# A change to a kernel

A Trainium2 kernel in Tile. Each change is traced through the code before it is run; then its result is given, and at the end why.

## The inputs

From the reference program:

~~~python
D_MODEL = 1024
BATCH = 1
SEQ = 512
DEPTH = 1
CHUNK = 64
Q_BLOCK = 128
D_A = D_MODEL // 2
N_A = 64
H_A = D_A // N_A
LORA_W = max(32, int(round(1.8 * D_A ** 0.5 / 32)) * 32)
LORA_A = max(32, int(round(1.8 * D_A ** 0.5 / 32)) * 32)
LORA_G = max(32, int(round(0.6 * D_A ** 0.8 / 32)) * 32)
LNX_EPS = 64e-5
D_B = D_MODEL // 2
HD_B = 64
H_B = D_B // HD_B
D_FF = ((8 * D_MODEL // 3 + 255) // 256) * 256
RMS_EPS = 1e-6
SHIFT_COLS = 3 * D_A + LORA_W + LORA_A + LORA_G
FOX_COLS = 3 * D_B + H_B
IN_COLS = SHIFT_COLS + FOX_COLS + 2 * D_MODEL
kernel_name = "rwkv7_fox_gated_macaron_block"
_drawn_inputs = setup_inputs
def setup_inputs(seed: int = 0) -> dict:
    key = jax.random.key(seed)
    ks = jax.random.split(key, 28)
    L = DEPTH
    f32 = jnp.float32
    def nrm(k, shape, scale):
        return jax.random.normal(k, shape, f32) * scale
    def gain(k, shape):
        return 1.0 + 0.05 * jax.random.normal(k, shape, f32)
    return {
        "x": nrm(ks[0], (BATCH, SEQ, D_MODEL), 1.0),
        "ffn1_norm": gain(ks[1], (L, D_MODEL)),
        "ffn1_w1": nrm(ks[2], (L, D_MODEL, D_FF), D_MODEL ** -0.5),
        "ffn1_w3": nrm(ks[3], (L, D_MODEL, D_FF), D_MODEL ** -0.5),
        "ffn1_w2": nrm(ks[4], (L, D_FF, D_MODEL), D_FF ** -0.5),
        "mix_norm": gain(ks[5], (L, D_MODEL)),
        "w_in": nrm(ks[6], (L, D_MODEL, IN_COLS), D_MODEL ** -0.5),
        "shift_mu": jax.random.uniform(ks[7], (L, SHIFT_COLS), f32),
        "rwkv_w0": jax.random.uniform(ks[8], (L, D_A), f32, -6.5, -1.5),
        "rwkv_w_up": nrm(ks[9], (L, LORA_W, D_A), 0.5 * LORA_W ** -0.5),
        "rwkv_a0": nrm(ks[10], (L, D_A), 0.1),
        "rwkv_a_up": nrm(ks[11], (L, LORA_A, D_A), LORA_A ** -0.5),
        "rwkv_g_up": nrm(ks[12], (L, LORA_G, D_A), LORA_G ** -0.5),
        "rwkv_k_k": 0.85 + 0.05 * jax.random.normal(ks[13], (L, D_A), f32),
        "rwkv_k_a": gain(ks[14], (L, D_A)),
        "rwkv_r_k": nrm(ks[15], (L, H_A, N_A), 0.1),
        "rwkv_lnx_g": gain(ks[16], (L, D_A)),
        "rwkv_lnx_b": nrm(ks[17], (L, D_A), 0.02),
        "rwkv_proj": nrm(ks[18], (L, D_A, D_MODEL), D_A ** -0.5),
        "fox_f_bias": 2.0 + 0.5 * jax.random.normal(ks[19], (L, H_B), f32),
        "fox_q_norm": gain(ks[20], (L, HD_B)),
        "fox_k_norm": gain(ks[21], (L, HD_B)),
        "fox_proj": nrm(ks[22], (L, D_B, D_MODEL), D_B ** -0.5),
        "w_out": nrm(ks[23], (L, D_MODEL, D_MODEL), D_MODEL ** -0.5),
        "ffn2_norm": gain(ks[24], (L, D_MODEL)),
        "ffn2_w1": nrm(ks[25], (L, D_MODEL, D_FF), D_MODEL ** -0.5),
        "ffn2_w3": nrm(ks[26], (L, D_MODEL, D_FF), D_MODEL ** -0.5),
        "ffn2_w2": nrm(ks[27], (L, D_FF, D_MODEL), D_FF ** -0.5),
        "final_norm": gain(jax.random.fold_in(key, 99), (D_MODEL,)),
    }
def setup_inputs(seed=0):
    import zlib
    import numpy as np
    out = dict(_drawn_inputs(seed))
    spreads = {}
    factors = {'rwkv_w_up': 8.0,
     'rwkv_a0': 5.371,
     'rwkv_k_k': 4.188,
     'rwkv_k_a': 3.855,
     'rwkv_lnx_g': 4.191,
     'rwkv_lnx_b': 8.0,
     'fox_q_norm': 7.86,
     'fox_k_norm': 8.0,
     'ffn2_norm': 3.047}
    for name, (base, spread) in spreads.items():
        noise = np.random.default_rng([zlib.crc32(name.encode()), seed]).standard_normal(out[name].shape)
        drawn = base * np.exp(spread * noise) if base else spread * noise
        out[name] = __import__('jax').numpy.asarray(drawn.astype(out[name].dtype))
    for name, factor in factors.items():
        out[name] = (out[name] * factor).astype(out[name].dtype)
    return out
~~~

## The kernel

This version passes the check below. Parts that the changes do not touch are left out, as marked.

~~~python
import math
from contextlib import ExitStack
import concourse.bass as bass
import concourse.tile as tile
from concourse import mybir
from concourse.masks import make_identity
from concourse._compat import with_exitstack
F32 = mybir.dt.float32
F32R = mybir.dt.float32r
BF16 = mybir.dt.bfloat16
AF = mybir.ActivationFunctionType
ALU = mybir.AluOpType
AX = mybir.AxisListType
PSUM = bass.MemoryType.PSUM
DRAM = bass.MemoryType.DRAM
P = 128
# ... lines 17 to 22 left out
NP = DA // P
C = 32
NC = T // C
# ... lines 26 to 49 left out
):
    nc = tc.nc
    class Queued:
        def __init__(q, eng, on=True):
            q.eng, q.last, q.on = eng, None, on
        def __getattr__(q, name):
            do = getattr(q.eng, name)
            def call(*a, **kw):
                with tc.issue_after(q.last.ins) if q.last else ExitStack():
# ... lines 59 to 66 left out
    cp = ctx.enter_context(tc.tile_pool(name="cp", bufs=1))
# ... lines 68 to 71 left out
    pr = ctx.enter_context(tc.tile_pool(name="pr", bufs=3, space=PSUM))
    pf = ctx.enter_context(tc.tile_pool(name="pf", bufs=3, space=PSUM))
    dp = ctx.enter_context(tc.tile_pool(name="dp", bufs=1, space=DRAM))
    def bank(name, pool_=None):
# ... lines 76 to 98 left out
    gmask = cp.tile([P, 2, C], F32, name="gmask")
# ... lines 100 to 210 left out
    class Norm:
# ... lines 212 to 249 left out
        def cols(s, ps, whi, wlo, m, holes=(), ks=range(KD), begin=True, end=True):
            mms = []
            for k in ks:
                with tc.issue_after(holes.pop(0).ins) if holes else ExitStack():
                    mms.append(mm3(ps, whi[:, k, 0:m], wlo[:, k, 0:m], s.hi[k][:], s.lo[k][:],
                                   begin and k == ks[0], end and k == ks[-1]))
            return mms
# ... lines 257 to 263 left out
    for _ in range(5):
        pe.matmul(warm[:, 0:P], ones, ones, start=True, stop=True)
    gtp = bank("gtp", pr)
# ... lines 267 to 269 left out
    with tc.tile_pool(name="x0", bufs=1) as x0:
# ... lines 271 to 287 left out
        def turn(c):
            xps[c] = bank("xtp", (pr, pf)[c % 2])
# ... lines 290 to 305 left out
        def w_hi(i, h):
            k = slice(*HEAD[h])
            qact.copy(fhi[i][:, k], fraw[i][:, k])
        def w_lo(i, h):
            k = slice(*HEAD[h])
# ... lines 311 to 324 left out
        def fill(n):
            for _ in range(n):
# ... lines 327 to 388 left out
    q0, q1, q2 = slice(0, 32), slice(32, 64), slice(64, 96)
    def masks():
        pool.memset(gmask[:], 1.0)
        for b in range(4):
            for j, strict in ((0, ALU.is_gt), (1, ALU.is_ge)):
                v = gmask[b * 32:(b + 1) * 32, j, :]
# ... lines 395 to 429 left out
    KH, TH, LO, HI = KF // 2, T // 2, slice(0, D // 2), slice(D // 2, D)
    BLOCKS, EARLY = (KF - 2) // 4, 2
    class Seven:
# ... lines 433 to 449 left out
        def four(s, g):
            with tc.issue_after(s.summed.ins):
                dve.tensor_tensor(s.lo[g][:, :, TH:], s.hi[g][:, :, 0:TH], s.e[g], op=ALU.add)
        def three(s, g):
            with tc.issue_after(s.summed.ins):
# ... lines 455 to 464 left out
        def load(s, n, g):
# ... lines 466 to 469 left out
            else:
                with tc.issue_after(loads[-1].ins):
# ... lines 472 to 482 left out
        def run(s):
            tc.keep_in_program_order(act.preload_act_table_set("natural_log_exp_and_others"))
            X, Y, Z, V = s.banks
            def mm(ps, n, i, k, fresh, cols=slice(0, T)):
# ... lines 487 to 553 left out
    class Wide:
        def __init__(s, hp, kind, nrm, w1, w3, w2, quads, residual, C=None):
# ... lines 556 to 559 left out
            s.A, s.B, s.C = [four("ca"), four("cd")], four("cb"), C or four("cc")
# ... lines 561 to 585 left out
        def plain(s, to, src):
            with tc.issue_after(loads[-1].ins):
# ... lines 588 to 623 left out
        def places(s):
            def two(tag, n):
                return [wp.tile([P, 2, T], F32R, tag=tag, name="s" + tag, bufs=n)[:] for _ in range(n)]
            raws, his, los = two("raw", 3), two("whi", 2), two("wlo", 2)
            s.ring = [(raws[0], raws[1]), (raws[2], s.extra[:]), (his[0], los[0]), (his[1], los[1])]
        def spots(s):
            P0, P1, P2 = [[bank(f"P{n}{i}", q_) for i in range(2)] for n, q_ in enumerate((pm, pf, pr))]
            P3 = [bank("P30", pf), bank("P31", pr)]
# ... lines 632 to 665 left out
        def turn(s, fs, half):
            u = s.u[half]
            for f in fs:
                for i in range(2):
                    b = 2 * half + i
                    pe.transpose(s.turns[f][:, b * P:(b + 1) * P], u[:, i, f * P:(f + 1) * P], ident[:])
            for f in fs:
                cols = slice(half * TH, (half + 1) * TH)
# ... lines 674 to 764 left out
        def blocks(s, pa, pb, more):
# ... lines 766 to 783 left out
            for m, (b, n) in enumerate(s.order):
# ... lines 785 to 791 left out
                for h in range(2):
                    wh, wl = s.ring[(2 * m + h) % 4]
                    for i in range(2):
                        for k in range(2):
                            c = slice(i * P, (i + 1) * P)
# ... lines 797 to 834 left out
            sv.slots.append(tuple(tmp("g5", (P, 1, T), F32R)[:] for _ in range(2)))
# ... lines 836 to 840 left out
    class Middle(Seven):
        PARTED = LO, None
        def turn(s, c, bs, ps, behind):
            with tc.issue_after(behind.ins):
# ... lines 845 to 868 left out
    def tail(s, behind):
# ... lines 870 to 873 left out
        with tc.issue_after(s.parts[0].ins):
# ... lines 875 to 883 left out
    def spread_root(dg, behind):
        ps = bank("rows", pr)
        with tc.issue_after(behind.ins):
# ... lines 887 to 896 left out
    C1 = [op.tile([P, 2, T], F32, name=f"cc{h}")[:] for h in range(2)]
    sums = [op.tile([P, NB], F32, name=f"ss{i}") for i in range(2)]
    with tc.tile_pool(name="hp", bufs=1) as hp:
# ... lines 900 to 905 left out
        wide.ssum, pa, pb = bank("ssum", pr), bank("pa", pr), bank("pb", pf)
# ... lines 907 to 928 left out
    with ExitStack() as mx:
        rp = mx.enter_context(tc.tile_pool(name="rp", bufs=1))
        sctx = ExitStack()
        sp = sctx.enter_context(tc.tile_pool(name="sp", bufs=1))
        G = [[sp.tile([P, NC, 2, C], F32, name=f"G{p}{q}", tag=f"G{p}{q}") for q in range(2)] for p in range(NP)]
        BKs = [sp.tile([P, NC, 2, C], F32, name=f"BK{p}", tag=f"BK{p}") for p in range(NP)]
# ... lines 935 to 955 left out
        mms = mix.cols(psa[0:72, :], *wa, 72, [seven1.turned] * 2, ks=(4, 5), end=False)
        tail(seven1, mms[-1])
        mms = mix.cols(psa[0:72, :], *wa, 72, [seven1.turned] * 2, ks=(6, 7), begin=False, end=False)
        mms = mix.cols(psg[0:96, :], *wg, 96, [mms[-1]] * 4, ks=range(4, KD), end=False)
        mms = mix.cols(psa[0:72, :], *wa, 72, [mms[-1]] * 4, ks=range(4), begin=False)
        mms = mix.cols(psg[0:96, :], *wg, 96, [mms[-1]] * 4, ks=range(4), begin=False)
        with tc.issue_after(seven1.parts[0].ins), tc.issue_after(seven1.parts[1].ins):
            diag = root(rc[:])
        spread_root(diag, mms[1])
# ... lines 965 to 996 left out
        act.on, act.last = True, None
        ready[2 * DA] = load_w(win(2 * DA), KD, P)
        lw, lx = [codes[:, i] for i in range(2)]
        act.copy(lw[q0], la[q0, :])
        act.copy(lw[q2], la[q0, :])
        dve.tensor_tensor(lw[q1], la[q0, :], f32(lw[q0]), op=ALU.subtract)
        act.copy(lx[q1], la[q1, :])
        act.copy(lx[q0], la[q1, :])
        dve.tensor_tensor(lx[q2], la[q1, :], f32(lx[q1]), op=ALU.subtract)
        act.on = False
        zslots = [h for g in G[3] for h in (g[:, 0:8], g[:, 8:16])] + [BKs[3][:, 0:8], BKs[3][:, 8:16]]
        zslots = [h.rearrange("p c a t -> p (c a t)") for h in zslots] + spare[0:2]
        spread = []
        for o, c0, mu in ((spare[2], DA, 4), (spare[3], 0, 0)):
            ps = bank("pk", pf)
            spread = mix.cols(ps[:], *ready.pop(c0), P)
            shifted(o, normed(ps), P, PAR_MU + mu)
        za = []
        for p in range(NP):
            za.append((zslots[2 * p], zslots[2 * p + 1]))
            for i, (w_, x_, par0, o) in enumerate(((uw, lw, PAR_W0, zslots[2 * p]), (ux, lx, PAR_A0, zslots[2 * p + 1]))):
                ps = bank("pz", (pr, pf)[i])
                with tc.issue_after(spread[2 * p + i].ins):
                    pe.matmul(ps[:], w_[0:96, p * P:(p + 1) * P], x_[0:96, :], start=True, stop=True)
                tc.keep_in_program_order(act.activation(o, ps[:], AF.Sigmoid, bias=pc(par0 + p)))
        logs = tc.keep_in_program_order(act.preload_act_table_set("natural_log_exp_and_others"))
        xctx.close()
        fctx = ExitStack()
        vtp = fctx.enter_context(tc.tile_pool(name="vtp", bufs=1, side="right"))
        pctx = ExitStack()
        t2 = pctx.enter_context(tc.tile_pool(name="t2", bufs=1, side="right"))
        cmask = t2.tile([P, T], F32, name="cmask")
        pool.memset(cmask[:], 1.0)
        pool.memset(cmask[:].rearrange("p (c t) -> p c t", t=C)[:, :, 0:1], 0.0)
        PC = rp.tile([P, NP, NC], F32, name="PC")
        Ld = dp.tile([P, C, C], F32, name="Ld")
        Td = dp.tile([P, C, C], F32, name="Td")
        V4 = rp.tile([P, NP, T], F32, name="V4", tag="V4")
        vs = [V4[:, p] for p in range(NP)]
        bsave = dp.tile([NP, P, T], F32, name="bsave")
        ch = lambda t: t[:].rearrange("p (c t) -> p c t", t=C)
        alt = {"Pi": Tall[:, 0:T], "kk": Tall[:, T:2 * T], "Pp": Tall[:, 2 * T:2 * T + NC * (C + 1)]}
        def prep(name, p, n=T):
            if p % 2 == 0:
                return alt[name]
            t = t2.tile([P, n], F32, name=name, tag=name)
            return t[:]
        def work(name, dt=F32):
            late = name in ("kka", "rk", "bon")
            return t2.tile([P, T], dt, name=name, tag="sb" if late else "sa", bufs=3 if late else 5)
        def column(c0, p, o, mu):
            ps = bank("pk")
            mms = mix.cols(ps[:], *(ready.pop(c0 + p * P, None) or load_w(win(c0 + p * P), KD, P)), P)
            u = t2.tile([P, T], F32, name="u", tag="u", bufs=3)
            dve.tensor_tensor(u[:], ps[:], mix.rstd[:], op=ALU.mult)
            shifted(o, u, P, PAR_MU + mu + p)
            return mms
        gsave = dp.tile([2 * KD, P, T], F32, name="gsave")
        class Columns:
            def __init__(s, name, at):
                s.ps = bank(name)
                s.w = load_w(win(at), KD, P)
            def go(s, ks=range(KD), behind=()):
                s.mms = mix.cols(s.ps[:], *s.w, P, [behind] if behind else [], ks, ks[0] == 0, ks[-1] == KD - 1)
                return s.mms[-1]
        class Gate(Columns):
            def __init__(s, m):
                s.m = m
                super().__init__("pgt", COL_GA + m * P)
            def out(s, plain=False):
                g = xp.tile([P, T], F32, tag="acc", name="gs", bufs=2)
                if plain:
                    dve.tensor_copy(g[:], s.ps[:])
                elif s.m < NP:
                    dve.tensor_tensor(g[:], s.ps[:], mix.rstd[:], op=ALU.mult)
                else:
                    act.copy(g[:], s.ps[:])
                nc.gpsimd.dma_start(gsave[s.m], g[:])
        def plain_gate(m):
            gate = Gate(m)
            gate.go()
# ... lines 1078 to 1083 stand in the diff
            else:
                k, r = [t2.tile([P, T], F32, name=f"{n}{p}")[:] for n in "kr"]
            v = vs[p]
            cz, a = za[p]
            BK = BKs[p]
            if p:
                column(DA, p, k, 4)
            kk = prep("kk", p)
            act.activation(kk[:], k[:], AF.Copy, scale=pc(PAR_KK + p))
            sq = work("ksq")
            act.activation(sq[:], kk[:], AF.Square)
            hi, lo = work("khi", F32R), work("klo", F32R)
            split(hi[:], lo[:], sq[:])
            t = work("kt")
            act.activation(t[:], a[:], AF.Identity, bias=nka[:, p:p + 1], scale=pc(PAR_KA + p))
            dve.scalar_tensor_tensor(k[:], t[:], 1.0, k[:], op0=ALU.add, op1=ALU.mult)
            with tc.issue_after(after[-1].ins) if after else ExitStack():
                dve.tensor_tensor_scan(cz[:], cmask[:], cz[:], initial=0.0, op0=ALU.mult, op1=ALU.add)
            Pp = prep("Pp", p, NC * (C + 1)).rearrange("p (c t) -> p c t", t=C + 1)
            pool.memset(Pp[:, :, 0:1], 1.0)
            Pi = prep("Pi", p)
            with tc.issue_after(logs.ins):
                act.activation(Pi[:], cz[:], AF.Exp, scale=DEC)
                act.activation(Pp[:, :, 1:C + 1], ch(cz), AF.Exp, scale=-DEC)
            pool.tensor_copy(PC[:, p, :], Pp[:, :, C])
            after.append(dve.tensor_tensor(BK[:, :, 1, :], ch(k), ch(Pi), op=ALU.mult))
            mms = column(0, p, r, 0) if p else spread
            ps = bank("pn", pf)
            with tc.issue_after(mms[2].ins):
                pe.matmul(ps[:], bonesr[:], hi[:], start=True, stop=False)
                pe.matmul(ps[:], bonesr[:], lo[:], start=False, stop=True)
            rn = work("krn")
            act.activation(rn[:], ps[:], AF.Relu, bias=tiny[:, 1:2])
            with tc.issue_after(logs.ins):
                act.activation(rn[:], rn[:], AF.Ln, bias=tiny[:, 0:1])
            act.activation(rn[:], rn[:], AF.Exp, scale=-0.5)
            dve.tensor_tensor(kk[:], kk[:], rn[:], op=ALU.mult)
            ka = work("kka")
            dve.tensor_tensor(ka[:], kk[:], a[:], op=ALU.mult)
            dve.tensor_tensor(BK[:, :, 0, :], ch(ka), ch(Pi), op=ALU.mult)
            for q in range(2):
                s = slice(q * 64, (q + 1) * 64)
                dve.scalar_tensor_tensor(G[p][q][s, :, 0, :], ch(kk)[s], -1.0, Pp[s, :, 0:C],
                                         op0=ALU.mult, op1=ALU.mult)
            for q in range(2):
                s = slice(q * 64, (q + 1) * 64)
# ... lines 1130 to 1154 stand in the diff
                nc.gpsimd.dma_start(Ld[un:un + NC].rearrange("c s t -> s c t"), G[p][q][r0:r0 + C, :, 0, :])
                pool.memset(G[p][q][r0:r0 + C, :, 0, :], 0.0)
            rk = work("rk")
            dve.scalar_tensor_tensor(rk[:], r[:], pc(PAR_RK + p), k[:], op0=ALU.mult, op1=ALU.mult)
            ps = bank("pn", pr)
            hi, lo = work("rhi", F32R), work("rlo", F32R)
            split(hi[:], lo[:], rk[:])
            with tc.issue_after(gm.ins):
                pe.matmul(ps[:], bonesr[:], hi[:], start=True, stop=False)
                pe.matmul(ps[:], bonesr[:], lo[:], start=False, stop=True)
            bon = work("bon")
            dve.tensor_tensor(bon[:], ps[:], v[:], op=ALU.mult)
            act.activation(bon[:], bon[:], AF.Identity, bias=pc(PAR_LB + p))
            nc.sync.dma_start(bsave[p], bon[:])
        for p in range(NP):
            step(p)
        pctx.close()
        t2 = fctx.enter_context(tc.tile_pool(name="fx", bufs=1, side="right"))
        Lu = Ls[:].rearrange("p a b -> p (a b)").rearrange("p (s t) -> p s t", t=C)
        nc.gpsimd.dma_start(Lu, Ld[:])
        pool.memset(Tall[:], 0.0)
        TT = t2.tile([P, 2 * T], F32, tag="pt", name="TT")
        pool.memset(TT[:], 0.0)
        pool.memset(TT[:, 0:C * C:C + 1], 1.0)
        TT = TT[:].rearrange("p (a b) -> p a b", b=C)
        prod = t2.tile([P, C * C // 4], F32, name="prod", tag="tr", bufs=2)
        for t in range(C - 1):
            n, m = t + 1, C - 1 - t
            pv = prod[:, 0:n * m].rearrange("p (a b) -> p a b", b=m)
            dve.tensor_tensor(pv, TT[:, 0:n, t:t + 1].broadcast_to([P, n, m]),
                              Lu[:, t, n:C].unsqueeze(1).broadcast_to([P, n, m]), op=ALU.mult)
            inv = dve.tensor_tensor(TT[:, 0:n, n:C], TT[:, 0:n, n:C], pv, op=ALU.add)
        tw = nc.scalar.dma_start(Td[:], TT)
        Tb = Tall[:].rearrange("p (a c t) -> p a c t", a=2, c=NC)
        tv = Td[:].rearrange("(q i u) s t -> q i s u t", q=2, i=2)
        for i in range(2):
            for q in range(2):
                o = i * 64 + q * C
                nc.gpsimd.dma_start(
# ... lines 1194 to 1201 stand in the diff
                c0, s.par0 = ((COL_Q, PAR_Q), (COL_KF, PAR_K))[n]
                s.o = t2.tile([P, T], F32, name=f"qk{c0}{p}", tag=f"qk{c0}{p}")
                s.at = c0 + p * P
            def weights(s):
                super().__init__("pq", s.at)
            def load(s):
                s.weights()
                s.go()
            def out(s):
                dve.tensor_tensor(s.o[:], s.ps[:], mix.rstd[:], op=ALU.mult)
            def high(s):
                s.hi = s.part(0) if s.part else tmp("shi", dt=F32R)
                act.copy(s.hi[:], s.sq[:])
            def square(s):
                s.sq = tmp("qsq")
                act.activation(s.sq[:], s.o[:], AF.Square)
            def sum(s, behind=None):
                lo = s.part(1) if s.part else tmp("slo", dt=F32R)
                dve.tensor_tensor(lo[:], s.sq[:], f32(s.hi[:]), op=ALU.subtract)
                s.ps = bank("pq2", pf)
                with tc.issue_after(behind.ins) if behind else ExitStack():
                    for i, part in enumerate((s.hi, lo)):
                        last = pe.matmul(s.ps[:], bonesr[:], part[:], start=i == 0, stop=i == 1)
                return last
            def log(s):
                s.rn = tmp("qrn")
                act.activation(s.rn[:], s.ps[:], AF.Ln, bias=epsr[:, 0:1], scale=1.0 / 64)
            def root(s):
                qks["last"] = act.activation(s.rn[:], s.rn[:], AF.Exp, scale=-0.5)
            def scale(s):
                dve.scalar_tensor_tensor(s.o[:], s.o[:], pc(s.par0), s.rn[:], op0=ALU.mult, op1=ALU.mult)
        def each(rows, *names):
            for name in names:
                for r in rows:
                    getattr(r, name)()
        qks = {}
        vw = [load_w([(0, W[k0 * P:(k0 + 2) * P, COL_VF:COL_VF + 512])], 2, 512, dve) for k0 in range(0, KD, 2)]
        vt = []
        vps = [bank(f"pv{b}", q_) for b, q_ in zip(range(NB), (pm, pm, pf, pf))]
        for kg, (wh, wl) in enumerate(vw):
            for b in range(NB):
                bs = slice(b * P, (b + 1) * P)
                for k in range(2):
                    kk = kg * 2 + k
                    mm3(vps[b][:], mix.hi[kk][:, bs], mix.lo[kk][:, bs], wh[:, k, :], wl[:, k, :],
                        kk == 0, kk == KD - 1)
        for b in range(NB):
            o = vtp.tile([P, T], F32, name=f"vt{b}", tag=f"vt{b}")
            act.activation(o[:], vps[b][:], AF.Copy, scale=rc[:, b:b + 1])
            vt.append(o)
        plain_gate(NP)
        plain_gate(NP + 1)
        FR = slice(64, 72)
        nf = t2.tile([P, T], F32, name="nf", tag="tr", bufs=2)
        act.activation(nf[FR, :], fz[FR, :], AF.Abs)
        act.activation(nf[FR, :], nf[FR, :], AF.Exp, scale=-1.0)
        act.activation(nf[FR, :], nf[FR, :], AF.Ln, bias=onec[FR, 0:1])
        klc = [t2.tile([P, T], F32R, name=f"klc{q}", tag=f"klc{q}") for q in range(2)]
        for q in range(2):
            pool.memset(f32(klc[q][:]), 0.0)
        rows = [Rows(p, n) for p in range(2) for n in range(2)]
        a0, b0, a1, b1 = rows
        for r in (a0, b0):
            r.load()
            act.copy(r.o[:], r.ps[:])
        a1.load()
        b1.weights()
        at = b1.go(range(2))
        written(True)
        dve.last, pe.last = inv, at
        for r in (a0, b0):
            dve.tensor_tensor(r.o[:], r.o[:], mix.rstd[:], op=ALU.mult)
        dve.scalar_tensor_tensor(nf[FR, :], fz[FR, :], 0.0, nf[FR, :], op0=ALU.min, op1=ALU.subtract)
        a0.square()
        a0.high()
        b0.square()
        dve.tensor_tensor_scan(fz[FR, :], ones[FR, 0:1].broadcast_to([8, T]), nf[FR, :], initial=0.0, op0=ALU.mult, op1=ALU.subtract)
        at = b1.go(range(2, 5), a0.sum(at))
        a1.out()
        b0.high()
        ahead = Gate(NP + 2)
        at = b1.go(range(5, 7), b0.sum(at))
# ... lines 1284 to 1299 left out
        at = ahead.go(range(7))
# ... lines 1301 to 1308 left out
        for q in range(2):
            pool.memset(Rs[0][half(q), :, q, :], 0.0)
            for i in range(4):
                o = (1 - q) * 64
                pool.memset(Rs[i][o:o + 32, :, q, :], 0.0)
                pool.tensor_copy(Ds[i][half(q), :, q, :],
                                 ident[half(q), half(q)].unsqueeze(1).broadcast_to([64, NP, 64]))
        plan = Plan(dict(PE=3.5, DVE=1.9), pr=3, pf=2, pm=1, w=1, raw=3, t=4, gs=2, tr=2, Xs=2)
# ... lines 1317 to 1323 left out
        def turn_v(c):
            Y["vp"] = vp = pr.tile([P, NP, 2, 64], F32, tag="b", name="vp")
            for p in range(NP):
                pe.transpose(vp[0:64, p].rearrange("p a b -> p (a b)"), vs[p][:, c * C:(c + 2) * C], ident[:])
        def turn_b(c):
            Y["bp"] = bp = pr.tile([P, NP, 2, 64], F32, tag="b", name="bp")
# ... lines 1330 to 1336 left out
        def copy_b(c, j):
            for q in range(2):
                act.copy(Ds[(c + j) % 4][half(1 - q), :, q, :], Y["bp"][half(j), :, q, :])
        def stage(c, *behind):
            v = op("PE", 0.44, on(turn_v, c), *behind, rank=SIDE, takes=["pr"], kind="t")
            v = [op("ACT", 0.74, on(copy_v, c, j), v, rank=SCAN, frees=["pr"] * j) for j in range(2)]
            b = op("PE", 0.44, on(turn_b, c), *behind, rank=SIDE, takes=["pr"], kind="t")
            b = [op("ACT", 0.74, on(copy_b, c, j), b, rank=SCAN, frees=["pr"] * j) for j in range(2)]
            for j in range(2):
                staged[c + j] = v[j], b[j]
        def product_x(c):
            Y["x"] = xps = pr.tile([P, 2, 64], F32, tag="b", name="xps")
            for p, q in ((3, 1), (1, 1), (3, 0), (1, 0), (2, 1), (0, 1), (2, 0), (0, 0)):
                o = (p // 2) * 64 + q * C
                pe.matmul(xps[o:o + C, p % 2, :], G[p][q][:, c, 0, :], Rs[c % 4][:, p, q, :], start=True, stop=True,
# ... lines 1352 to 1355 left out
        def product_u(c):
            Y["u"] = ups = pr.tile([P, 2, 64], F32, tag="b", name="ups")
            for p in (0, 2, 1, 3):
                h = half(p // 2)
# ... lines 1360 to 1365 left out
        def products_sy(c):
            R, Dt = Rs[c % 4], Ds[c % 4]
            if c + 1 < NC:
                Y["s"] = sps = pr.tile([P, NP, 64], F32, tag="b", name="sps")
                for p in range(NP)[::-1]:
                    for q in range(2):
                        for i in range(2):
                            o, m = q * 64 + i * C, slice(i * C, (i + 1) * C)
                            pe.matmul(sps[o:o + C, p, :], Dt[:, p, q, m], R[:, p, q, :], start=True, stop=True,
                                      tile_position=(0, o))
            Y["y", c] = yps = pr.tile([P, 2, 64], F32, tag="b", name="yps")
            for q in range(2):
                for p in range(NP)[::-1]:
                    pe.matmul(yps[p * C:(p + 1) * C, q, :], G[p][q][:, c, 1, :], R[:, p, q, :], start=True, stop=True,
# ... lines 1380 to 1382 left out
        def turn_y(c):
            Y["yt", c] = yt = pr.tile([P, 4, NP, C], F32, tag="b", name="yt")
# ... lines 1385 to 1389 left out
        def scale_s(c):
            for q in range(2):
                dve.tensor_tensor(Rs[(c + 1) % 4][half(q), :, q, :], Y["s"][half(q)],
                                  PC[half(q), :, c:c + 1].broadcast_to([64, NP, 64]), op=ALU.mult)
# ... lines 1394 to 1398 left out
        for c in range(NC):
            more = c + 1 < NC
            e = op("PE", 0.22, on(product_x, c), *staged[c], *states.get(c, [begin]), rank=SCAN, takes=["pr"], kind="m")
            e = op("DVE", 0.22, copy_x, e, rank=SCAN, takes=["Xs"], frees=["pr"])
            e = op("PE", 0.24, on(product_u, c), e, rank=SCAN, takes=["pr"], frees=["Xs"], kind="u")
            e = op("ACT", 1.07, on(copy_u, c), e, rank=SCAN, frees=["pr"])
            e = chunk[c] = op("PE", 0.69 if more else 0.23, on(products_sy, c), e, rank=SCAN, takes=["pr"] * (1 + more), kind="m")
            if more:
                states[c + 1] = [op("DVE", 0.86, on(scale_s, c), e, rank=SCAN, frees=["pr"])]
            read_y.append(op("ACT", 0.27, on(copy_y, c), e, rank=SIDE, frees=["pr"]))
            if c % 2 == 0 and c + 2 < NC:
                stage(c + 2, e)
            if c % 4 == 3:
                e = op("PE", 0.44, on(turn_y, c - 3), *read_y[-4:], rank=SIDE, takes=["pr"], kind="t")
                op("ACT", 0.59, on(copy_yt, c - 3), e, rank=SIDE, frees=["pr"])
# ... lines 1414 to 1487 left out
        class Pair:
# ... lines 1489 to 1491 left out
            def split_q(s, q, n):
                h_ = half(q)
# ... lines 1494 to 1496 left out
            def split_k(s, q, n):
                h_, g_, kb = half(q), half(1 - q), s.kb
# ... lines 1499 to 1504 left out
                elif n == 2:
                    dve.tensor_copy(qb[q][g_, :], sel[g_, h:h + 1].broadcast_to([64, T]))
# ... lines 1507 to 1520 left out
        class Block:
# ... lines 1522 to 1526 left out
            def logits(s, q):
                s.lp[q] = pf.tile([P, T], F32, tag="b", name="lp")
                for b in s.bl:
                    n, bs = (b + 1) * P, slice(b * P, (b + 1) * P)
# ... lines 1531 to 1533 left out
            def of(s, q, b):
                mx = s.pair.mx[q]
                return slice(s.at[b], s.at[b] + (b + 1) * P), mx[:, b:b + 1], mx[:, NB + b:NB + b + 1]
            def maximum(s, q, b):
                if s.pair.mx is None:
                    s.pair.mx = [tp.tile([P, 2 * NB], F32, tag=f"mx{i}", name=f"mx{i}", bufs=2) for i in range(2)]
                n, top, _ = s.of(q, b)
# ... lines 1541 to 1546 left out
            def divide(s, q):
                sums = s.pair.mx[q][:, NB + s.bl[0]:NB + s.bl[-1] + 1]
                dve.reciprocal(sums, sums)
                for b in s.bl:
                    n, _, sum_ = s.of(q, b)
# ... lines 1552 to 1624 left out
        gslot = halves([g for gg in G for g in gg])
        tslot = [Tall[:, i * T:(i + 1) * T] for i in range(4)]
        ya = [duo(f"BK{p}", f"ya{p}", F32R) for p in range(NP)]
# ... lines 1628 to 1638 left out
        def first(p):
            ycs[p] = bank("yc", pr)
# ... lines 1641 to 1713 left out
        for m in range(KD):
            nc.gpsimd.dma_start(slot[m], gsave[m])
            if NP <= m < NP + 3:
                with tc.issue_after(read[-1].ins):
                    dve.tensor_tensor(slot[m], slot[m], mix.rstd[:], op=ALU.mult)
        def late_tanh(m, behind):
            if m < NP + 3:
                with tc.issue_after(behind.ins):
# ... lines 1722 to 1732 left out
        mh = [h[:, i] for h in [duo(f"G{p}{q}", f"mh{p}{q}", F32R) for p in (2, 3) for q in range(2)] for i in range(2)]
# ... lines 1734 to 1740 left out
        for m in range(KD):
            wh, wl = load_w([(0, w_out[0][:, m * P:(m + 1) * P])], KD, P)
            ps = bank("pw")
            with tc.issue_after(done.ins) if m else ExitStack():
# ... lines 1745 to 1749 left out
    class Last(Seven):
        PARTED = (slice(0, TH), slice(TH, T))
# ... lines 1752 to 1757 left out
        def whole(s, b, cols, other):
# ... lines 1759 to 1764 left out
            bs = slice(b * P, (b + 1) * P)
# ... lines 1766 to 1770 left out
        def done(s, n):
            if n == 1:
                nc.sync.dma_start(s.fg, final_norm.unsqueeze(0).broadcast_to([P, D]))
# ... lines 1774 to 1779 left out
        def finished(s, i, cols):
# ... lines 1781 to 1783 left out
            b, (rest, nr, r) = slice(i, i + 1), s.wide.small[1:4]
            if cols == s.parts[1]:
                rest = s.wide.small[0]
                with tc.issue_after(s.summed.ins):
# ... lines 1788 to 1794 left out
            for j, queue in enumerate((nc.sync, nc.scalar)):
                low, high = [slice(h + j * TH, h + (j + 1) * TH) for h in (0, T)]
# ... lines 1797 to 1802 left out
    with tc.tile_pool(name="hp", bufs=1) as hp:
# ... lines 1804 to 1815 left out
        ps = [bank("pa"), bank("pb", pr)]
        wide.ssum = bank("ssum", pr)
# ... lines 1818 to 1835 left out
        pa, pb = bank("pa", pr), bank("pb", pf)
# ... lines 1837 to 1865 left out
~~~

## The check

Each version is built for the chip and then run in the instruction-level simulator with its race detector on. The run must end, and the outputs must be finite and agree with the reference within bounds. A version can fail by a data race, a semaphore race, a deadlock, NaN or inf, wrong values, a read of memory that it has not written, or a refusal by the build. The simulator fills memory that was never written with NaN and refuses most reads of bytes that still belong to an earlier tile. Tile gives a tile its slot at its first write; tiles of one tag take their slots in the order in which the code first writes them, while other ready work may be reordered; a deadlock over slots is found when the kernel is built.

## Change 1, to the kernel above

~~~diff
--- before.py
+++ after.py
@@ -1078,6 +1078,8 @@
             gate.out()
             return gate.mms
         after = []
+        def half(q):
+            return slice(q * 64, (q + 1) * 64)
         def step(p):
             if p % 3 == 0:
                 k, r = spare[2], spare[3]
@@ -1130,25 +1132,26 @@
                 dve.tensor_tensor(G[p][q][s, :, 1, :], ch(r)[s], Pp[s, :, 1:C + 1], op=ALU.mult)
             column(2 * DA, p, v, 8)
             mms = plain_gate(p)
-            gps = [pr.tile([P, 8, 2, C], F32, tag="b", name="gp") for _ in range(2)]
+            gps = [pr.tile([P, 2, 4, 2, C], F32, tag="b", name="gp") for _ in range(2)]
             for a_ in range(2):
                 with tc.issue_after(mms[5].ins):
                     for c in range(8):
                         for q in range(2):
                             g = (a_ + q) % 2
                             s = slice(q * 64, (q + 1) * 64)
-                            o = slice((1 - q) * 64, (2 - q) * 64)
+                            o = half((q + c + 1) % 2)
                             cc = g * 8 + c
-                            gm = pe.matmul(gps[g][o, c], BK[s, cc], G[p][q][s, cc], start=True, stop=True)
+                            gm = pe.matmul(gps[g][o, q, c // 2], BK[s, cc], G[p][q][s, cc], start=True, stop=True)
             for a_ in range(2):
                 for q in range(2):
                     g = (a_ + q) % 2
-                    o = slice((1 - q) * 64, (2 - q) * 64)
-                    dve.tensor_tensor(
-                        G[p][q][o, g * 8:(g + 1) * 8].rearrange("p c a t -> p c (a t)"),
-                        gps[g][o].rearrange("p c a t -> p c (a t)"),
-                        gmask[o].rearrange("p a t -> p (a t)").unsqueeze(1).broadcast_to([64, 8, 2 * C]),
-                        op=ALU.mult)
+                    for odd in range(2):
+                        o = half((q + odd + 1) % 2)
+                        dve.tensor_tensor(
+                            G[p][q][half(1 - q), g * 8 + odd:g * 8 + 8:2].rearrange("p c a t -> p c (a t)"),
+                            gps[g][o, q].rearrange("p c a t -> p c (a t)"),
+                            gmask[o].rearrange("p a t -> p (a t)").unsqueeze(1).broadcast_to([64, 4, 2 * C]),
+                            op=ALU.mult)
             for q in range(2):
                 r0 = (1 - q) * 64
                 un = (q * NP + p) * NC
@@ -1194,8 +1197,6 @@
                     Tb[o:o + C].rearrange("p a c t -> p (a c) t")[:, :, q * C:(q + 1) * C], tv[q, i])
         def heads():
             return [(p, q) for p in range(NP) for q in range(2)]
-        def half(q):
-            return slice(q * 64, (q + 1) * 64)
         class Rows(Columns):
             def __init__(s, p, n):
                 s.part = (lambda i: t2.tile([P, T], F32R, name=f"{'hl'[i]}{n}", tag=f"{('qa', 'kb')[n]}{i}")) if p < 2 else None
~~~

### Trace

1. The diff, hunk by hunk.
- Hunk 1 defines `half(q)` ahead of `step`; a name only.
- Hunk 2 reshapes the two `gp` tiles (pool `pr`, tag "b") from `[P, 8, 2, C]` to `[P, 2, 4, 2, C]`. It changes the matmul's output partitions to `half((q + c + 1) % 2)` and its columns to `[q, c // 2]`. It splits each masked copy into `G[p][q]` in two (`odd`), with new slices of `G`, `gps` and `gmask`.
- Hunk 3 removes the later definition of `half`.

2. The name `half`. It now stands before `step`, in the same enclosing function, with the same body. `Rs[0][half(q), ...]`, `copy_b` and `split_q` come later and still find it. `Tall`'s DMA loop uses `o` and not `half`.

3. PSUM space. `ch` cuts T into chunks of C = 32, and T is the sequence of 512, so NC = 16; this agrees with `g * 8 + c` running 0 to 15. The new tile holds 2·4·2·32 = 512 fp32 = 2048 bytes per partition, one bank, as 8·2·32 did. There are still two tiles of tag "b" against `bufs=3`. One matmul writes 64 fp32 columns, inside the bank.

4. Matmul destinations. `BK[s, cc]` is 64 rows by 64 columns, so the output has 64 partitions. The column offset is q·256 + (c // 2)·64.
- a_=0, c=0, q=0: g=0, cc=0, o=half(1), `gps[0]` columns 0-63.
- a_=0, c=0, q=1: g=1, cc=8, o=half(0), `gps[1]` columns 256-319.
- a_=0, c=1, q=0: g=0, cc=1, o=half(0), `gps[0]` columns 0-63.
- a_=0, c=1, q=1: g=1, cc=9, o=half(1), `gps[1]` columns 256-319.
- a_=0, c=4, q=0: cc=4, half(1), `gps[0]` columns 128-191.
- a_=1, c=0, q=0: g=1, cc=8, half(1), `gps[1]` columns 0-63.
- a_=1, c=7, q=1: g=0, cc=7, o=half(1), `gps[0]` columns 448-511.

Does any region get two writes, or none? A tile has 2 halves × 2 q × 4 column groups = 16 regions. It receives 8 c × 2 q matmuls. For fixed q, the pair (c // 2, parity of c) is unique, and the parity picks the half. Each region is written exactly once.

5. Accumulation bits. Every matmul has `start=True, stop=True`. The Trainium skill, page "PSUM — Partial Sum Buffer", states that such a matmul clears bits over bank × quadrants and leaves data it does not write in place. Nothing here accumulates, so earlier results in the bank stay readable.

6. Row tiles in one bank. The same page warns that TensorE writes from different row tiles into one bank × quadrant collide. The row tile is `s`, set by q. Within a_=0, bank `gps[0]` takes q=0 only and `gps[1]` q=1 only; within a_=1 they swap. The question lies at the seam between the two values of a_.
- Before the change, `o` depended on q alone. In `gps[0]`, q=0 wrote partitions 64-127 and q=1 wrote 0-63, so the two row tiles never shared a quadrant.
- After the change, q=0 writes `gps[0]` on half(1) for even c and on half(0) for odd c: all four quadrants.
- q=1 writes `gps[0]` on half(0) for even c and on half(1) for odd c: all four quadrants again, at columns 256-511.

7. The seam, in issue order.
- #15: a_=0, c=7, q=0: rows 0-63, `gps[0]`, half(0), columns 192-255.
- #16: a_=0, c=7, q=1: rows 64-127, `gps[1]`, half((1+7+1)%2)=half(1), columns 448-511.
- #17: a_=1, c=0, q=0: rows 0-63, `gps[1]`, half(1), columns 0-63.
- #18: a_=1, c=0, q=1: rows 64-127, `gps[0]`, half(0), columns 256-319.

#16 and #17 are written next to each other. They come from different row tiles and write the same bank on partitions 64-127. #15 and #18 do the same in `gps[0]` on partitions 0-63. The page says different addresses in one bank × quadrant still collide, so the disjoint columns give no protection.

8. Is the pair ordered? `tc.issue_after(mms[5].ins)` adds a NoSync edge to the gate matmul, not between `gm` matmuls. Tile gives two TensorE instructions queue order only. The Trainium skill, page "TensorE: Matmul & The Clock Gate", states that matmuls start and end in program order, and also that matmuls of distinct row groups run concurrently, a few ns apart. So queue order does not keep #17's writes apart from #16's.
- Could a wait on another engine separate them? The inputs `BK[s, cc]` and `G[p][q][s, cc]` are written by DVE before the loop.
- The masked copies write `G[p][q][half(1 - q)]`, outside `s`, and are traced after all 32 matmuls.
- If the scheduler moves other PE work in between, the pairs (q=0, q=1) in one bank × quadrant still have no semaphore between them.

The suspicion stays open: an unsynchronised bank conflict in `step(0)`, at 64 columns per matmul.

9. The masked copies, values. For (g, q, odd) the output `G[p][q][half(1 - q), g*8+odd : g*8+8 : 2]` names chunks with c = odd + 2j, j = 0..3. The source `gps[g][o, q]` with o = half((q+odd+1)%2) holds at j the matmul with c // 2 = j and parity odd. For q=0, odd=1, g=1, that is chunks 9, 11, 13, 15, from `gps[1]` partitions 0-63, columns 0-255, into partitions 64-127. All three operands have shape [64, 4, 64]. The indices match step 4.

10. The mask. Does `gmask[o]` equal the old `gmask[half(1 - q)]`? `masks()` loops b over four blocks of 32 partitions, with `strict` chosen by j. The select line itself (395 onward) is left out, so any dependence on b is not visible. All 128 partitions are written by `pool.memset(gmask[:], 1.0)`.

11. Operand legality. There is one PSUM input and one SBUF input, both starting at `o`; the output for odd=1 starts in the other half. The Trainium skill, page "VectorE: DVE Perf Modes", has the compiler compare the start partitions of SBUF inputs, and only `gmask` is one. The hang condition needs two SBUF inputs in different quadrants and does not arise. The stepped slice leaves a and t contiguous, so `(a t)` merges, and dim 0 is still the partition.

12. DVE neighbours. Eight copies replace four, on disjoint outputs. Each reads a bank that PE writes, and Tile serialises same-bank pairs of two engines within a tile. The `Ld` DMA and `memset` of `G[p][q][r0:r0 + C, :, 0, :]` follow as tracked dependencies on the same partitions. No wait was removed.

13. Weighing. Space, coverage, indices and DVE operands close in steps 3, 4, 9 and 11. The mask rests on unprinted lines and would show only later as values. The fault met first is in steps 7 and 8: row tiles 0 and 64 now write one bank × quadrant with queue order only, first in `step(0)`. The missing semaphore holds on every schedule. The forecast is a PSUM bank conflict reported as a data race.

Verdict before the run: it fails with a data race (chance of passing: 35 in 100).

### Result

The version failed with a data race.

~~~text
PsumBankConflict: PSUM bank conflict (core 0): PE WRITE(gp_2913) and the earlier PE WRITE(gp_2913) both use PSUM bank 4, partitions 64-95, and nothing orders them: the earlier instruction is PE instruction #1754 and engine PE is only synchronized with PE instructions through #1711. PSUM collision: two Tensor Engine matmuls from different row tiles (stationary operands at SBUF partitions 64 and 0, tiling mode 64x64) write the same PSUM bank quadrant (partitions 64-127 and 64-127) without ordering. The PE array runs different row tiles of one tiling mode concurrently; on trn2 this is NRT error 1004 (PSUM_COLLISION) at 4 or more fp32 columns per matmul and silently wrong sums at 1-2 columns.
Prior Instruction I-2929 :  PE Matmult out=[dt.float32@gp_2913_set+33216:[[512, 64], [1, 64]]] in=[dt.float32@G01_2539_set+66496:[[1024, 64], [1, 64]], dt.float32@BK0_2546_set+66496:[[1024, 64], [1, 64]]] start_tensor_calc=True stop_tensor_calc=True tile_size=(64, 64) tile_position=(64, 64) 
Current Instruction I-2930 :  PE Matmult out=[dt.float32@gp_2913_set+32768:[[512, 64], [1, 64]]] in=[dt.float32@G00_2538_set+512:[[1024, 64], [1, 64]], dt.float32@BK0_2546_set+512:[[1024, 64], [1, 64]]] start_tensor_calc=True stop_tensor_calc=True tile_size=(64, 64) tile_position=(0, 64) 
~~~

## Trying a fix

Steps 7 and 8 found this fault. I-2929 is #16 (`BK0` offset 66496 = 64·1024 + 960, chunk 15, row tile 64); I-2930 is #17 (offset 512, chunk 8, row tile 0). Both write `gps[1]`, partitions 64-127. Each row tile needs its own bank, so `gps` is indexed by `q`.

~~~diff
--- before.py
+++ after.py
@@ -1142,5 +1142,5 @@
                             o = half((q + c + 1) % 2)
                             cc = g * 8 + c
-                            gm = pe.matmul(gps[g][o, q, c // 2], BK[s, cc], G[p][q][s, cc], start=True, stop=True)
+                            gm = pe.matmul(gps[q][o, g, c // 2], BK[s, cc], G[p][q][s, cc], start=True, stop=True)
             for a_ in range(2):
                 for q in range(2):
@@ -1150,5 +1150,5 @@
                         dve.tensor_tensor(
                             G[p][q][half(1 - q), g * 8 + odd:g * 8 + 8:2].rearrange("p c a t -> p c (a t)"),
-                            gps[g][o, q].rearrange("p c a t -> p c (a t)"),
+                            gps[q][o, g].rearrange("p c a t -> p c (a t)"),
                             gmask[o].rearrange("p a t -> p (a t)").unsqueeze(1).broadcast_to([64, 4, 2 * C]),
                             op=ALU.mult)
~~~

Row tile 0 now writes only `gps[0]` and row tile 64 only `gps[1]`, for every `a_` and `c`. Each bank still gets 16 distinct regions, 2 halves × 2 `g` × 4 column groups, and first writes keep their order. The copies read the same indices, with no new tile or slot. The remaining risk is `gmask`, whose select lines are left out; its two halves are likely equal. Chance of passing: 90 in 100.

The patched version passed the check.

The run confirms that two lines suffice: row tiles 0 and 64 no longer share a `gp` bank, so the fault is cured without added order (the patched version was not run on a chip). The try's "Each row tile needs its own bank" is too strict: in the kernel before the change both row tiles wrote each `gp` bank, on separate quadrants. The parity-dependent halves and split copies stay; what is given up is one bank per `g`. The forecast's remark on `gmask` is a guess at left-out lines, and the pass shows only agreement within the check's bounds.

## Why change 1 failed

The rule is from the Trainium skill's "PSUM — Partial Sum Buffer": different row tiles may not write one bank × quadrant at once, whatever the columns. In the passing kernel `o = slice((1 - q) * 64, (2 - q) * 64)` gave each q its own quadrants, so sharing `gps[g]` was safe. A chip would be harmed if the two overlap: that page reports error 1004 at 4 or more fp32 columns, and these write 64 (not run on a chip).

The trace in hindsight. Step 7 decided it, and step 8 held: no wait separates the pair.

Step 10 rested on the left-out select line of `masks()`. The patched version reads `gmask[o]` with the same `o` and still writes `half(1 - q)`, so its pass settles that doubt and step 11's shifted output for the check only, build and simulator (not run on a chip). The second pair of step 7, #15 and #18 in `gps[0]`, is the same fault, not reported by the message; the patched version lacks it.

To carry over. When a change alters which PSUM bank or partitions a matmul writes, or its row tile, list for each bank × quadrant which row tiles (operand start partitions) write it; two row tiles of one tiling mode there need a wait or an explicit drain between them, separate banks or, as in the kernel before the change, separate quadrants, since queue order and disjoint columns do not protect them.
